# Layer-1 gate projection moved to a packed high/low weight layout, with the halves summed on the vector engine

A Trainium2 kernel in raw Bass, reviewed for correctness before it was run.

## The reference

~~~python
import math
import jax
import jax.numpy as jnp
from jax import lax
import numpy as np
D_MODEL = 1024
BATCH = 1
SEQ = 512
DEPTH = 2
RMS_EPS = 1e-6
ROPE_THETA = 500000.0
HEAD_DIM = 64
ROPE_DIMS = HEAD_DIM // 4
Q_BLOCK = 128
NEG_INF = -1e30
MLSTM_HEADS = 4
MLSTM_HEAD_DIM = D_MODEL // 2 // MLSTM_HEADS
MLSTM_W = MLSTM_HEADS * MLSTM_HEAD_DIM
MLSTM_CHUNK = 64
CONV_WIDTH = 4
DIFF_HEADS = 4
DIFF_HEAD_DIM = D_MODEL // 2 // DIFF_HEADS // 2
DIFF_W = DIFF_HEADS * 2 * DIFF_HEAD_DIM
NSA_HEADS = D_MODEL // HEAD_DIM
NSA_KV_HEADS = 4
NSA_HEAD_DIM = HEAD_DIM
NSA_Q_W = NSA_HEADS * NSA_HEAD_DIM
NSA_KV_W = NSA_KV_HEADS * NSA_HEAD_DIM
CMP_BLOCK = 32
CMP_STRIDE = 16
CMP_HIDDEN = 256
SEL_BLOCK = 64
N_SEL = 6
N_LOCAL = 2
WINDOW = 256
NSA_Q_BLOCK = 32
FORCE_SCORE = 1e4
FFN_HIDDEN = -(-8 * D_MODEL // (3 * 256)) * 256
EVEN_SPLITS = (2 * MLSTM_W, MLSTM_W, MLSTM_W, MLSTM_HEADS, MLSTM_HEADS, DIFF_W, DIFF_W, DIFF_W)
ODD_SPLITS = (NSA_Q_W,) + (NSA_KV_W,) * 6 + (3 * NSA_HEADS,)
kernel_name = "hybrid_mlstm_diffattn_nsa_swiglu"
def rmsnorm(x, g):
    xf = x.astype(jnp.float32)
    y = xf * lax.rsqrt(jnp.mean(xf * xf, axis=-1, keepdims=True) + RMS_EPS)
    return (y * g.astype(jnp.float32)).astype(x.dtype)
def split_cols(t, sizes):
    return jnp.split(t, np.cumsum(sizes)[:-1].tolist(), axis=-1)
def partial_rope(x, pos):
    half = ROPE_DIMS // 2
    inv_freq = ROPE_THETA ** (-jnp.arange(half, dtype=jnp.float32) / half)
    ang = pos.astype(jnp.float32)[:, None] * inv_freq[None, :]
    cos = jnp.cos(ang)[:, None, :]
    sin = jnp.sin(ang)[:, None, :]
    xr = x[..., :ROPE_DIMS].astype(jnp.float32)
    x1, x2 = xr[..., :half], xr[..., half:]
    rot = jnp.concatenate([x1 * cos - x2 * sin, x2 * cos + x1 * sin], axis=-1)
    return jnp.concatenate([rot.astype(x.dtype), x[..., ROPE_DIMS:]], axis=-1)
def causal_depthwise_conv(x, w):
    c = x.shape[-1]
    return lax.conv_general_dilated(
        x, w[:, None, :].astype(x.dtype), window_strides=(1,),
        padding=[(CONV_WIDTH - 1, 0)], dimension_numbers=("NWC", "WIO", "NWC"),
        feature_group_count=c)
def mlstm_chunkwise(q, k, v, log_i, log_f):
    B, H, S, dk = q.shape
    dv = v.shape[-1]
    L = MLSTM_CHUNK
    nc = S // L
    f32 = jnp.float32
    chunk = lambda t: jnp.moveaxis(t.astype(f32).reshape(B, H, nc, L, *t.shape[3:]), 2, 0)
    qc = chunk(q)
    kc = chunk(k) * (dk ** -0.5)
    vc = chunk(v)
    ic = chunk(log_i)
    bc = jnp.cumsum(chunk(log_f), axis=-1)
    causal = jnp.tril(jnp.ones((L, L), dtype=bool))
    def step(carry, inp):
        C, n, m = carry
        qt, kt, vt, bt, it = inp
        logw = jnp.where(causal, bt[..., :, None] - bt[..., None, :] + it[..., None, :], -jnp.inf)
        inter = bt + m[..., None]
        m_t = jnp.maximum(inter, jnp.max(logw, axis=-1))
        w_intra = jnp.exp(logw - m_t[..., None])
        w_inter = jnp.exp(inter - m_t)
        s = jnp.einsum('bhtd,bhsd->bhts', qt, kt) * w_intra
        num = jnp.einsum('bhts,bhsv->bhtv', s, vt) + w_inter[..., None] * jnp.einsum('bhvd,bhtd->bhtv', C, qt)
        den = jnp.sum(s, axis=-1) + w_inter * jnp.einsum('bhd,bhtd->bht', n, qt)
        h = num / jnp.maximum(jnp.abs(den), jnp.exp(-m_t))[..., None]
        b_last = bt[..., -1]
        g = b_last[..., None] - bt + it
        m_new = jnp.maximum(b_last + m, jnp.max(g, axis=-1))
        wk = jnp.exp(g - m_new[..., None])
        decay = jnp.exp(b_last + m - m_new)
        C_new = decay[..., None, None] * C + jnp.einsum('bhs,bhsv,bhsd->bhvd', wk, vt, kt)
        n_new = decay[..., None] * n + jnp.einsum('bhs,bhsd->bhd', wk, kt)
        return (C_new, n_new, m_new), h
    init = (jnp.zeros((B, H, dv, dk), f32), jnp.zeros((B, H, dk), f32), jnp.zeros((B, H), f32))
    _, hs = lax.scan(step, init, (qc, kc, vc, bc, ic))
    return hs.transpose(1, 0, 3, 2, 4).reshape(B, S, H, dv)
def diff_attention(q, k, v, lam):
    B, S, H, _, dk = q.shape
    nq = S // Q_BLOCK
    qb = jnp.moveaxis(q.reshape(B, nq, Q_BLOCK, H, 2, dk), 1, 0)
    kpos = jnp.arange(S)
    scale = dk ** -0.5
    def block(args):
        qi, start = args
        s = jnp.einsum('bqhjd,bkhjd->bhjqk', qi, k).astype(jnp.float32) * scale
        qpos = start + jnp.arange(Q_BLOCK)
        s = jnp.where(kpos[None, :] <= qpos[:, None], s, -jnp.inf)
        p = jax.nn.softmax(s, axis=-1)
        a = p[:, :, 0] - lam * p[:, :, 1]
        return jnp.einsum('bhqk,bkhv->bqhv', a.astype(v.dtype), v)
    out = lax.map(block, (qb, jnp.arange(nq) * Q_BLOCK))
    return jnp.moveaxis(out, 0, 1).reshape(B, S, H, v.shape[-1])
def mlstm_diff_mixer(y, pos, layer_idx, w_in, conv_w, b_igate, b_fgate, mlstm_norm,
                     lam_q1, lam_k1, lam_q2, lam_k2, diff_norm, w_out):
    B, S, _ = y.shape
    qk_m, v_m, o_m, i_pre, f_pre, q_d, k_d, v_d = split_cols(y @ w_in, EVEN_SPLITS)
    qk_m = jax.nn.silu(causal_depthwise_conv(qk_m, conv_w))
    q_m, k_m = jnp.split(qk_m, 2, axis=-1)
    heads = lambda t: t.reshape(B, S, MLSTM_HEADS, MLSTM_HEAD_DIM).transpose(0, 2, 1, 3)
    log_i = (i_pre + b_igate).astype(jnp.float32).transpose(0, 2, 1)
    log_f = jax.nn.log_sigmoid((f_pre + b_fgate).astype(jnp.float32)).transpose(0, 2, 1)
    h_m = mlstm_chunkwise(heads(q_m), heads(k_m), heads(v_m), log_i, log_f)
    h_m = rmsnorm(h_m, mlstm_norm).astype(y.dtype) * jax.nn.sigmoid(o_m).reshape(B, S, MLSTM_HEADS, MLSTM_HEAD_DIM)
    qd = partial_rope(q_d.reshape(B, S, 2 * DIFF_HEADS, DIFF_HEAD_DIM), pos).reshape(B, S, DIFF_HEADS, 2, DIFF_HEAD_DIM)
    kd = partial_rope(k_d.reshape(B, S, 2 * DIFF_HEADS, DIFF_HEAD_DIM), pos).reshape(B, S, DIFF_HEADS, 2, DIFF_HEAD_DIM)
    vd = v_d.reshape(B, S, DIFF_HEADS, 2 * DIFF_HEAD_DIM)
    lam_init = 0.8 - 0.6 * math.exp(-0.3 * layer_idx)
    lam = (jnp.exp(jnp.sum(lam_q1.astype(jnp.float32) * lam_k1.astype(jnp.float32)))
           - jnp.exp(jnp.sum(lam_q2.astype(jnp.float32) * lam_k2.astype(jnp.float32))) + lam_init)
    o_d = diff_attention(qd, kd, vd, lam)
    o_d = rmsnorm(o_d, diff_norm) * (1.0 - lam_init)
    mixed = jnp.concatenate([h_m.reshape(B, S, MLSTM_W), o_d.reshape(B, S, DIFF_W)], axis=-1)
    return mixed @ w_out
def compress_blocks(kv, pos_emb, w1, w2):
    B, S, G, d = kv.shape
    r = CMP_BLOCK // CMP_STRIDE
    n_chunks = S // CMP_STRIDE
    n_cmp = n_chunks - r + 1
    ch = kv.reshape(B, n_chunks, CMP_STRIDE, G, d)
    blocks = jnp.concatenate([ch[:, j:j + n_cmp] for j in range(r)], axis=2)
    blocks = blocks + pos_emb[None, None, :, None, :]
    flat = blocks.transpose(0, 1, 3, 2, 4).reshape(B, n_cmp, G, CMP_BLOCK * d)
    return jax.nn.silu(flat @ w1) @ w2
def selection_cover(seq):
    r = CMP_BLOCK // CMP_STRIDE
    n_cmp = seq // CMP_STRIDE - r + 1
    n_blk = seq // SEL_BLOCK
    cs = np.arange(n_cmp) * CMP_STRIDE
    bs = np.arange(n_blk) * SEL_BLOCK
    inter = np.minimum(cs[:, None] + CMP_BLOCK, bs[None, :] + SEL_BLOCK) - np.maximum(cs[:, None], bs[None, :])
    return jnp.asarray(np.clip(inter, 0, None) / CMP_BLOCK, dtype=jnp.float32)
def nsa_mixer(y, pos, w_in, cmp_pos_k, cmp_w1_k, cmp_w2_k, cmp_pos_v, cmp_w1_v, cmp_w2_v, b_gate, w_out):
    B, S, _ = y.shape
    G, HPG, d = NSA_KV_HEADS, NSA_HEADS // NSA_KV_HEADS, NSA_HEAD_DIM
    scale = d ** -0.5
    q, k_c, v_c, k_s, v_s, k_w, v_w, gate_pre = split_cols(y @ w_in, ODD_SPLITS)
    kvh = lambda t: t.reshape(B, S, G, d)
    q = q.reshape(B, S, NSA_HEADS, d)
    q_rot = partial_rope(q, pos)
    kc = compress_blocks(kvh(k_c), cmp_pos_k, cmp_w1_k, cmp_w2_k)
    vc = compress_blocks(kvh(v_c), cmp_pos_v, cmp_w1_v, cmp_w2_v)
    n_cmp = kc.shape[1]
    cmp_end = jnp.arange(n_cmp) * CMP_STRIDE + (CMP_BLOCK - 1)
    n_blk = S // SEL_BLOCK
    n_sel = min(N_SEL, n_blk)
    cover = selection_cover(S)
    k_blocks = partial_rope(kvh(k_s), pos).reshape(B, n_blk, SEL_BLOCK, G, d).transpose(0, 3, 1, 2, 4)
    v_blocks = kvh(v_s).reshape(B, n_blk, SEL_BLOCK, G, d).transpose(0, 3, 1, 2, 4)
    pad = ((0, 0), (WINDOW, 0), (0, 0), (0, 0))
    kw_pad = jnp.pad(partial_rope(kvh(k_w), pos), pad)
    vw_pad = jnp.pad(kvh(v_w), pad)
    gates = jax.nn.sigmoid(gate_pre.reshape(B, S, NSA_HEADS, 3) + b_gate).reshape(B, S, G, HPG, 3)
    bi = jnp.arange(B)[:, None, None, None]
    gi = jnp.arange(G)[None, :, None, None]
    jb = jnp.arange(n_blk)
    nq = S // NSA_Q_BLOCK
    Qb = NSA_Q_BLOCK
    to_blocks = lambda t: jnp.moveaxis(t.reshape(B, nq, Qb, G, HPG, t.shape[-1]), 1, 0)
    def block(args):
        qp, qr, g, start = args
        qpos = start + jnp.arange(Qb)
        s_c = jnp.einsum('bqghd,bngd->bghqn', qp, kc).astype(jnp.float32) * scale
        vis_c = cmp_end[None, :] <= qpos[:, None]
        p_c = jax.nn.softmax(jnp.where(vis_c, s_c, NEG_INF), axis=-1) * vis_c
        o_c = jnp.einsum('bghqn,bngd->bqghd', p_c.astype(vc.dtype), vc)
        imp = jnp.einsum('bghqn,nj->bgqj', p_c, cover)
        rel = (qpos // SEL_BLOCK)[:, None] - jb[None, :]
        forced = (jb[None, :] == 0) | ((rel >= 0) & (rel < N_LOCAL))
        score = jnp.where(rel >= 0, jnp.where(forced, FORCE_SCORE, imp), -1.0)
        _, idx = lax.top_k(score, n_sel)
        k_g = k_blocks[bi, gi, idx].reshape(B, G, Qb, n_sel * SEL_BLOCK, d)
        v_g = v_blocks[bi, gi, idx].reshape(B, G, Qb, n_sel * SEL_BLOCK, d)
        kp = (idx[..., None] * SEL_BLOCK + jnp.arange(SEL_BLOCK)).reshape(B, G, Qb, n_sel * SEL_BLOCK)
        mask_s = (kp <= qpos[None, None, :, None])[:, :, None]
        s_s = jnp.einsum('bqghd,bgqmd->bghqm', qr, k_g).astype(jnp.float32) * scale
        p_s = jax.nn.softmax(jnp.where(mask_s, s_s, NEG_INF), axis=-1)
        o_s = jnp.einsum('bghqm,bgqmd->bqghd', p_s.astype(v_g.dtype), v_g)
        kwin = lax.dynamic_slice_in_dim(kw_pad, start, WINDOW + Qb, axis=1)
        vwin = lax.dynamic_slice_in_dim(vw_pad, start, WINDOW + Qb, axis=1)
        kp_w = start - WINDOW + jnp.arange(WINDOW + Qb)
        dist = qpos[:, None] - kp_w[None, :]
        mask_w = (dist >= 0) & (dist < WINDOW) & (kp_w[None, :] >= 0)
        s_w = jnp.einsum('bqghd,bkgd->bghqk', qr, kwin).astype(jnp.float32) * scale
        p_w = jax.nn.softmax(jnp.where(mask_w, s_w, NEG_INF), axis=-1)
        o_w = jnp.einsum('bghqk,bkgd->bqghd', p_w.astype(vwin.dtype), vwin)
        return g[..., 0:1] * o_c + g[..., 1:2] * o_s + g[..., 2:3] * o_w
    out = lax.map(block, (to_blocks(q), to_blocks(q_rot), to_blocks(gates), jnp.arange(nq) * Qb))
    return jnp.moveaxis(out, 0, 1).reshape(B, S, NSA_Q_W) @ w_out
def swiglu_ffn(h, norm_g, w_gate, w_up, w_down):
    y = rmsnorm(h, norm_g)
    return (jax.nn.silu(y @ w_gate) * (y @ w_up)) @ w_down
def setup_inputs(seed: int = 0) -> dict:
    key = jax.random.key(seed)
    keys = iter(jax.random.split(key, 64))
    nrm = lambda shape, s: jax.random.normal(next(keys), shape, jnp.float32) * s
    gain = lambda shape: 1.0 + nrm(shape, 0.02)
    D = D_MODEL
    p0 = sum(EVEN_SPLITS)
    p1 = sum(ODD_SPLITS)
    d = NSA_HEAD_DIM
    return {
        "x": nrm((BATCH, SEQ, D), 1.0),
        "l0_mix_norm": gain((D,)),
        "l0_w_in": nrm((D, p0), D ** -0.5),
        "l0_conv_w": nrm((CONV_WIDTH, 2 * MLSTM_W), CONV_WIDTH ** -0.5),
        "l0_b_igate": nrm((MLSTM_HEADS,), 0.1),
        "l0_b_fgate": 3.0 + nrm((MLSTM_HEADS,), 0.5),
        "l0_mlstm_norm": gain((MLSTM_HEADS, MLSTM_HEAD_DIM)),
        "l0_lam_q1": nrm((DIFF_HEAD_DIM,), 0.1),
        "l0_lam_k1": nrm((DIFF_HEAD_DIM,), 0.1),
        "l0_lam_q2": nrm((DIFF_HEAD_DIM,), 0.1),
        "l0_lam_k2": nrm((DIFF_HEAD_DIM,), 0.1),
        "l0_diff_norm": gain((DIFF_HEADS, 2 * DIFF_HEAD_DIM)),
        "l0_w_out": nrm((MLSTM_W + DIFF_W, D), (MLSTM_W + DIFF_W) ** -0.5),
        "l0_ffn_norm": gain((D,)),
        "l0_w_gate": nrm((D, FFN_HIDDEN), D ** -0.5),
        "l0_w_up": nrm((D, FFN_HIDDEN), D ** -0.5),
        "l0_w_down": nrm((FFN_HIDDEN, D), FFN_HIDDEN ** -0.5),
        "l1_mix_norm": gain((D,)),
        "l1_w_in": nrm((D, p1), D ** -0.5),
        "l1_cmp_pos_k": nrm((CMP_BLOCK, d), 0.02),
        "l1_cmp_w1_k": nrm((CMP_BLOCK * d, CMP_HIDDEN), (CMP_BLOCK * d) ** -0.5),
        "l1_cmp_w2_k": nrm((CMP_HIDDEN, d), CMP_HIDDEN ** -0.5),
        "l1_cmp_pos_v": nrm((CMP_BLOCK, d), 0.02),
        "l1_cmp_w1_v": nrm((CMP_BLOCK * d, CMP_HIDDEN), (CMP_BLOCK * d) ** -0.5),
        "l1_cmp_w2_v": nrm((CMP_HIDDEN, d), CMP_HIDDEN ** -0.5),
        "l1_b_gate": nrm((NSA_HEADS, 3), 0.1),
        "l1_w_out": nrm((NSA_Q_W, D), NSA_Q_W ** -0.5),
        "l1_ffn_norm": gain((D,)),
        "l1_w_gate": nrm((D, FFN_HIDDEN), D ** -0.5),
        "l1_w_up": nrm((D, FFN_HIDDEN), D ** -0.5),
        "l1_w_down": nrm((FFN_HIDDEN, D), FFN_HIDDEN ** -0.5),
        "final_norm": gain((D,)),
    }
def reference(x, l0_mix_norm, l0_w_in, l0_conv_w, l0_b_igate, l0_b_fgate, l0_mlstm_norm,
              l0_lam_q1, l0_lam_k1, l0_lam_q2, l0_lam_k2, l0_diff_norm, l0_w_out,
              l0_ffn_norm, l0_w_gate, l0_w_up, l0_w_down,
              l1_mix_norm, l1_w_in, l1_cmp_pos_k, l1_cmp_w1_k, l1_cmp_w2_k,
              l1_cmp_pos_v, l1_cmp_w1_v, l1_cmp_w2_v, l1_b_gate, l1_w_out,
              l1_ffn_norm, l1_w_gate, l1_w_up, l1_w_down, final_norm):
    pos = jnp.arange(x.shape[1], dtype=jnp.int32)
    mix_norms = (l0_mix_norm, l1_mix_norm)
    mix_params = (
        (l0_w_in, l0_conv_w, l0_b_igate, l0_b_fgate, l0_mlstm_norm,
         l0_lam_q1, l0_lam_k1, l0_lam_q2, l0_lam_k2, l0_diff_norm, l0_w_out),
        (l1_w_in, l1_cmp_pos_k, l1_cmp_w1_k, l1_cmp_w2_k,
         l1_cmp_pos_v, l1_cmp_w1_v, l1_cmp_w2_v, l1_b_gate, l1_w_out),
    )
    ffn_params = (
        (l0_ffn_norm, l0_w_gate, l0_w_up, l0_w_down),
        (l1_ffn_norm, l1_w_gate, l1_w_up, l1_w_down),
    )
    h = x
    for layer in range(DEPTH):
        y = rmsnorm(h, mix_norms[layer])
        if layer % 2 == 0:
            h = h + mlstm_diff_mixer(y, pos, layer, *mix_params[layer])
        else:
            h = h + nsa_mixer(y, pos, *mix_params[layer])
        h = h + swiglu_ffn(h, *ffn_params[layer])
    return rmsnorm(h, final_norm)
_drawn_inputs = setup_inputs
def setup_inputs(seed=0):
    import zlib
    import numpy as np
    out = dict(_drawn_inputs(seed))
    spreads = {}
    factors = {'l0_b_igate': 64.0,
     'l0_mlstm_norm': 7.226,
     'l0_lam_k1': 97.92,
     'l0_lam_q2': 6.933,
     'l0_lam_k2': 8.0,
     'l0_diff_norm': 4.838,
     'l0_ffn_norm': 3.962,
     'l1_mix_norm': 8.0,
     'l1_cmp_pos_k': 8.0,
     'l1_cmp_pos_v': 63.36,
     'l1_b_gate': 5.958,
     'l1_ffn_norm': 14.546,
     'final_norm': 24.435,
     'l0_lam_q1': 12.935}
    for name, (base, spread) in spreads.items():
        noise = np.random.default_rng([zlib.crc32(name.encode()), seed]).standard_normal(out[name].shape)
        drawn = base * np.exp(spread * noise) if base else spread * noise
        out[name] = jnp.asarray(drawn.astype(out[name].dtype))
    for name, factor in factors.items():
        out[name] = (out[name] * factor).astype(out[name].dtype)
    return out
~~~

## The kernel before

This version passed the check below.

Parts that the change does not touch are left out, as marked.

~~~python
from contextlib import ExitStack
import concourse.bass as bass
from concourse import mybir
ALU = mybir.AluOpType
ACT = mybir.ActivationFunctionType
AX = mybir.AxisListType
F32 = mybir.dt.float32
F32R = mybir.dt.float32r
P = 128
D = 1024
T = 512
KT = D // P
TT = T // P
FFN = 2816
HT = FFN // P
HALF = HT // 2
EPS = 1e-6
BIG = 1e30
GROUPS, HEADS, HD = 4, 16, 64
NSEL = 6
NCMP, CPAD = 31, 32
CHUNKS = 16
CCOLS = GROUPS * NCMP
LAM_INIT = 0.2
UNIT = HALF * P
VMW = 4 * (P + 1)
MIXED = 9
RAW, SPL = 4, 2
ABANKS = 4
C_CONV, C_MLN, C_DFN, C_POSK, C_POSV, PROWS = 40, 72, 76, 80, 96, 112
GAIN = [0, 8, 16, 24, 32]
K_IDENT, K_ONES, K_ROPEC, K_ROPES, K_CAUSAL, K_WIN = 0, 128, 256, 768, 1280, 1792
K_CADD, K_VIS, K_TRI, K_SEL, K_KLT, K_SA, K_SB, K_HALF, K_END = 2176, 2304, 2336, 2464, 2976, 3040, 3048, 3056, 3088
# ... lines 34 to 76 left out
UNIT_LIST = (L0_UNITS + run("WO0", 8) + run("UP0", 2 * HT) + run("DN0", 16) + L1_UNITS
             + run("WO1", 8) + run("UP1", 2 * HT) + run("DN1", 16))
UNITS = len(UNIT_LIST)
AT = {unit: u for u, unit in enumerate(UNIT_LIST)}
FIRST = {name: AT[name, 0] for name, _ in UNIT_LIST}
HALVED = [u + 1 for u, (name, _) in enumerate(UNIT_LIST) if name in ("C1K", "C1V") and UNIT_LIST[u + 1][0] != "VSW"]
HALVED.append(AT["WO1", 2])
WIDTH = {"IF": KT * 8, "GT": KT * 48, "DN0": UNIT, "DN1": UNIT}
# ... lines 85 to 90 left out
TILES = ([("X", b) for b in range(8)] + [("PAR", 0)]
# ... lines 92 to 99 left out
SLOTS = 20
SLOT0 = AT["QD", 0]
DECAY_AT = (9, 15, 19, 23)
OUT_PARTS = [[slice(0, T)], [slice(0, T)], [slice(0, T // 2), slice(T // 2, T)], [slice(0, T)]]
SPREAD = (1, 2, 1, 0)
# ... lines 105 to 136 left out
BANK = plan_banks()
SWAP = [i + 8 if i < 8 else i - 8 if i < 16 else i for i in range(32)]
SET_ORDER = [(3, 1), (2, 1), (2, 0), (3, 0), (1, 1), (1, 0), (0, 1), (0, 0)]
NSETS = TT * 2 * HEADS
DUP_AT = [("KS", 1), ("KW", 0), ("KW", 1), ("Q", 0)]
CMP_FIRST = {("VC", 1): 0, ("KS", 0): 1, ("KS", 1): 4, ("KW", 0): 6, ("KW", 1): 10, ("Q", 0): 12, ("Q", 1): 16,
# ... lines 143 to 154 left out
BATCHES = NSETS // 8
def batch_tiles(b):
    return set_tiles(*set_of(8 * b)[0:2])
ROUNDS = []
# ... lines 159 to 161 left out
LAST_ROUND = [max(k for k, sets in enumerate(ROUNDS) if sets[0] // 8 == b) for b in range(BATCHES)]
# ... lines 163 to 182 left out
VALUE_STEPS = []
# ... lines 184 to 193 left out
END_ROUND = values_end(BATCHES - 1) + 1
TAKES = []
# ... lines 196 to 198 left out
FIRST_TAKE = [next(t for t, tiles in enumerate(TAKES) if tiles[0][0] // 8 == b) for b in range(BATCHES)]
LAST_TAKE = {n: t for t, tiles in enumerate(TAKES) for n, _ in tiles}
# ... lines 201 to 220 left out
ROWS_AT = {17: [(2, 0)], 18: [(2, 1)], 19: [(3, 0)], 20: [(3, 1)], 24: [(1, 0), (1, 1)]}
ROWS = [rows for _k in sorted(ROWS_AT) for rows in ROWS_AT[_k]] + [(0, 0), (0, 1)]
# ... lines 223 to 227 left out
TURNS = []
# ... lines 229 to 232 left out
TURN_AT = {turn: p for p, turn in enumerate(TURNS)}
# ... lines 234 to 238 left out
def trunk(nc, A, consts, out):
    with ExitStack() as ctx:
# ... lines 241 to 247 left out
        def S(name):
            if name not in sems:
                sems[name] = ctx.enter_context(nc.semaphore(name))
# ... lines 251 to 297 left out
        pT = [row(f"diff_probs_T{s}", 41 + s, 1) for s in range(2)]
        osb = [place(f"head_rows{s}", P, F32, arena + 4 * (43 * T + s * P)) for s in range(2)]
        osq = place("head_squares", P, F32, arena + 4 * (43 * T + 2 * P))
        mixh = [row("mix_high_m", 4, 4, F32R), row("mix_high_d", 21, 4, F32R)]
        mixl = [row("mix_low_m", 0, 4, F32R), row("mix_low_d", 17, 4, F32R)]
        xnat = row("x_rows", 29, 8)
        grow = row("gate_rows", 29, 8)
        rcos = [row("rinv_cos0", 3, 1), row("rinv_cos1", 14, 1)]
        rsin = [row("rinv_sin0", 7, 1), row("rinv_sin1", 15, 1)]
        kturn = row("key_turned", 13, 1)
        prow = row("param_rows", 37, 1)
        lamv = row("lam_vectors", 38, 1)
        xsq = row("x_squares", 39, 2)
        ipre, fpre = row("i_pre", 41, 1)[0:4, :], row("f_pre", 42, 1)[0:4, :]
        gsum, godd = row("gate_sums", 43, 1)[0:64, :], row("gate_odd", 40, 1)[0:64, :]
        Gh = row("ffn_high", 0, HT, F32R)
        Gl = row("ffn_low", HT, HT, F32R)
        qraw = row("q_raw", 0, 8)
        gpre = row("gate_pre", 31, 1)[0:48, :]
        selm = row("sel_mask", 0, 4)
        tk = row("topk_work", 4, 2)
        qrot = row("q_rot", 8, 8)
        ksd = row("k_sel_dup", 16, 4)
        kwd = row("k_win_dup", 20, 4)
        vsw = row("v_sel_win", 24, 4)
        oacc = row("o_rows", 28, 8)
        kvd = [row("k_cmp_dup", 28, 4), row("v_cmp_dup", 32, 4)]
        kph = row("cmp_in_high", 36, 4, F32R)
        kpl = row("cmp_in_low", 40, 4, F32R)
        sr = [row(f"score{s}", r, 1) for s, r in enumerate((6, 41, 7, 40, 36, 37, 38, 39))]
        eT = [place(f"probs_T{s}", 8 * T, F32, y_at + 4 * 8 * T * s) for s in range(2)]
        osum = [row(f"branch_sums{s}", 42 + s, 1) for s in range(2)]
        vcb = row("vc_blocks", 42, 2)
        vhid = [row(f"v_hidden{s}", 28 + s, 1) for s in range(2)]
        cT = [row(f"cmp_probs_T{i}", 36 + i, 1) for i in range(TT - 1)]
        cT.append(place(f"cmp_probs_T{TT - 1}", T, F32, y_at + 4 * 8 * T))
        hrow = row("hidden_rows", 30, 1)
# ... lines 335 to 337 left out
        abank = [ctx.enter_context(nc.psum_tensor(f"acc{b}", [P, T], F32)) for b in range(ABANKS)]
        aux = ctx.enter_context(nc.psum_tensor("aux", [P, 4, T], F32))
# ... lines 340 to 342 left out
        FIN = [[abank[2], abank[3]], [aux[:, 2, :], aux[:, 3, :]], [abank[1], aux[:, 1, :]], [abank[2], abank[3]]]
        SCORE = [aux[:, 0, :], aux[:, 1, :], abank[2][:, :], abank[3][:, :]]
        TURN = [aux[:, 2, :], aux[:, 3, :], abank[1][:, :]]
        TR = abank[2][:, 0:P]
        OUT = [abank[3][:, :], aux[:, 2, :]]
# ... lines 348 to 372 left out
        def tcol(m):
            return slice(m * T, (m + 1) * T)
        def bank_free(tile):
            return S(f"bank_free{BANK[tile][0]}")
        def wait_bank(eng, tile, it=0, per=0):
            n = BANK[tile][1]
            if n:
                eng.wait_ge(bank_free(tile), n + it * per)
        def wait_taken(eng, tile, it=0, per=0):
            eng.wait_ge(bank_free(tile), BANK[tile][1] + 1 + it * per)
        def wait_unit(eng, u, it=0, per=0):
            eng.wait_ge(S("unit_done"), u + 1 + it * per)
        def width(u):
            return WIDTH.get(stage_of(u)[0], KT * P)
        def load(eng, u, view, src, it=0, per=0):
            if u >= RAW:
                eng.wait_ge(S("split_low"), u - RAW + 1 + it * per)
            eng.dma_start(view, src).then_inc(S(f"raw_in{u % RAW}"), 16)
        def if_columns(w, side):
            return w[:, 0:KT * P].rearrange("p (k s g h) -> p k s g h", s=2, g=2, h=32)[:, :, side, :, 0:4]
        def split_high(act, u, it=0, per=0):
            if u >= UNITS:
                return
            w = width(u)
            act.wait_ge(S(f"raw_in{u % RAW}"), 16 * loads_in_slot(u) + it * (16 * per // RAW))
            if u in HALVED:
                act.wait_ge(S("half_read"), HALVED.index(u) + 1)
                act.activation(wh[u % SPL][:, 0:w // 2], raw[u % RAW][:, 0:w // 2], ACT.Copy)\
                    .then_inc(S("half_high"), 1)
                wait_unit(act, u - SPL)
                act.activation(wh[u % SPL][:, w // 2:w], raw[u % RAW][:, w // 2:w], ACT.Copy)\
                    .then_inc(S("split_high"), 1)
                return
            if u >= SPL:
                wait_unit(act, u - SPL, it, per)
            dst, src = wh[u % SPL][:, 0:w], raw[u % RAW][:, 0:w]
            if u == FIRST["IF"]:
                dst, src = if_columns(wh[u % SPL], 0), src.rearrange("p (k g h) -> p k g h", g=2, h=4)
            act.activation(dst, src, ACT.Copy).then_inc(S("split_high"), 1)
        def split_low(dve, u, it=0, per=0):
            if u >= UNITS:
                return
            w = width(u)
            if u in HALVED:
                dve.wait_ge(S("half_high"), HALVED.index(u) + 1)
                dve.tensor_tensor(wl[u % SPL][:, 0:w // 2], raw[u % RAW][:, 0:w // 2],
                                  wh[u % SPL][:, 0:w // 2].bitcast(F32), ALU.subtract)
                dve.wait_ge(S("split_high"), u + 1)
                dve.tensor_tensor(wl[u % SPL][:, w // 2:w], raw[u % RAW][:, w // 2:w],
                                  wh[u % SPL][:, w // 2:w].bitcast(F32), ALU.subtract).then_inc(S("split_low"), 1)
                return
            dve.wait_ge(S("split_high"), u + 1 + it * per)
            dst, src, high = wl[u % SPL][:, 0:w], raw[u % RAW][:, 0:w], wh[u % SPL][:, 0:w]
            if u == FIRST["IF"]:
                dst, high = if_columns(wh[u % SPL], 1), if_columns(wh[u % SPL], 0)
                src = src.rearrange("p (k g h) -> p k g h", g=2, h=4)
            dve.tensor_tensor(dst, src, high.bitcast(F32), ALU.subtract).then_inc(S("split_low"), 1)
        def cmp_view(v, c):
            return kvd[v].rearrange("p (g t) -> p g t", t=T)[:, :, 2 * c:2 * c + 16 * (NCMP - 1) + 1:16]
        def turn_bank(turn):
            return TURN[TURN_AT[turn] % 3]
        def scores_at(n):
            c, w = score_column(n), batch_tiles(n // 8) * P
            return SCORE[score_bank(n)][:, c:c + w]
        def probs_at(n):
            c, w = probs_column(n), batch_tiles(n // 8) * P
            return sr[n % 8][:, c:c + w]
        def take_probs(eng, t):
            b = TAKES[t][0][0] // 8
            eng.wait_ge(S("s_turned"), t + 1)
            if b >= 2:
                eng.wait_ge(S("s_sum"), b - 1)
            dst, src = eT[b % 2][:, tcol(t - FIRST_TAKE[b])], turn_bank(("probs", t))
            if on_act(t):
                eng.activation(dst, src, ACT.Copy).then_inc(S("probs_by_act"), 1)
            else:
                eng.tensor_copy(dst, src).then_inc(S("probs_by_dve"), 1)
        def wait_probs(eng, t):
            eng.wait_ge(S("probs_by_act" if on_act(t) else "probs_by_dve"), taken_before(t))
# ... lines 452 to 535 left out
        def _(pe):
            def mm3(o, ah, al, bh, bl, first, last):
                pe.matmul(o, ah, bh, start=first, stop=False)
                pe.matmul(o, ah, bl, start=False, stop=False)
                return pe.matmul(o, al, bh, start=False, stop=last)
            def unit_split(u, it=0, per=0):
                pe.wait_ge(S("split_low"), u + 1 + it * per)
            def late_low_unit(u, tile):
# ... lines 544 to 550 left out
                for k in range(KT):
                    mm = pe.matmul(ps(tile)[:, :], wl[s][:, col(k)], yh[:, tcol(k)], start=False, stop=(k == KT - 1))
                    if k == 3 and u + SPL in HALVED:
                        mm.then_inc(S("half_read"), 1)
                mm.then_inc(S("unit_done"), 1)
            def feature_unit(u, tile, y_ready=None, it=0, per=0, uses=0, mid=None, source=None):
                s = u % SPL
# ... lines 558 to 563 left out
                for k in range(KT):
# ... lines 565 to 570 left out
                    if k == 3 and u + SPL in HALVED:
                        mm.then_inc(S("half_read"), 1)
                mm.then_inc(S("unit_done"), 1)
            def token_unit(u, tiles, j, fresh=False, behind=None):
                s = u % SPL
                pe.wait_ge(S("split_high"), u + 1)
                for i, tile in enumerate(tiles):
# ... lines 578 to 592 left out
                    if i == TT - 1:
                        mm.then_inc(S("unit_done"), 1)
                    elif u == AT["VSW", 3]:
                        mm.then_inc(S("rows_done"), 1)
# ... lines 597 to 606 left out
                                          grow[0:4, 5 * T + t * P:5 * T + (t + 1) * P], ident[0:4, 0:4])
                    mm.then_inc(S("gate_cols"), 1)
                else:
                    if i == 3:
                        pe.wait_ge(S("negM_taken"), 1)
                    pe.matmul(aux[:, SPREAD[i - 1], :], kc[:, K_SEL + (i - 1) * P:K_SEL + i * P],
                              grow[:, 6 * T:7 * T], start=True, stop=True).then_inc(S("negM_rows"), 1)
            def gate_unit(u, tile):
                s = u % SPL
                unit_split(u)
                wait_bank(pe, tile)
                for k in range(KT):
                    both, high = wh[s][:, col(k)], wh[s][:, k * P:k * P + 64]
                    if k:
                        pe.matmul(ps(tile)[0:64, :], high, yl[:, tcol(k)], start=False, stop=False)
                    mm = pe.matmul(ps(tile)[:, :], both, yh[:, tcol(k)], start=(k == 0), stop=(k == KT - 1))
                    if k == 0:
                        pe.matmul(ps(tile)[0:64, :], high, yl[:, tcol(k)], start=False, stop=False)
                mm.then_inc(S("unit_done"), 1)
            def narrow_unit(u, tile, n):
                s = u % SPL
                unit_split(u)
                wait_bank(pe, tile)
                for k in range(KT):
                    mm = mm3(ps(tile)[0:n, :], wh[s][:, k * n:(k + 1) * n], wl[s][:, k * n:(k + 1) * n],
                             yh[:, tcol(k)], yl[:, tcol(k)], k == 0, k == KT - 1)
                mm.then_inc(S("unit_done"), 1)
            def norm_columns(n):
                pe.wait_ge(S("sq_sum"), 9 * n)
                for i in range(TT):
                    mm = pe.matmul(aux[:, 0, 2 * i:2 * i + 2], tmp[0][:, col(i)], ones[:, 0:2], start=True, stop=True)
                mm.then_inc(S("norm_cols"), 1)
            def norm_rows(n):
                pe.wait_ge(S("norm_diag"), n + 1)
                pe.matmul(aux[:, 1, :], ones, tmp[3][:, 0:T], start=True, stop=True).then_inc(S("norm_rows"), 1)
            def warm(count):
                for w in range(count):
                    pe.matmul(aux[:, 0, 0:256], tmp[3][:, 0:P], tmp[3][:, 0:256], start=True, stop=True)
            def features_in(q):
                for m in (2 * q, 2 * q + 1):
                    pe.wait_ge(S("x_first" if m == 0 else f"x_in{q}"), 16)
                    wait_bank(pe, ("X", m))
                    for i in range(TT):
                        f = i * D + m * P
                        mm = pe.transpose(ps(("X", m))[:, col(i)], xnat[:, f:f + P], ident)
                    mm.then_inc(S("x_turned"), 1)
            def first_products(j, kk):
# ... lines 654 to 673 left out
                if kk == 1:
                    last.then_inc(S("unit_done"), 1)
            pe.wait_ge(S("warm_in"), 1)
            warm(4)
# ... lines 678 to 783 left out
            def mixed_unit(c):
                unit_split(FIRST["WO0"] + c)
                wait_bank(pe, ("WO0", c))
                for k in range(KT):
                    mm = mixed_product(c, k, k == 0, k == KT - 1)
                mm.then_inc(S("unit_done"), 1)
            unit_split(FIRST["WO0"])
            wait_bank(pe, ("WO0", 0))
# ... lines 792 to 801 left out
            pe.wait_ge(S("mix_low"), MIXED)
            mixed_product(0, 3, False, True).then_inc(S("unit_done"), 1)
            for k in (0, 1, 2):
                mixed_product(1, k, False, False)
            mixed_product(1, 3, False, True).then_inc(S("unit_done"), 1)
            for c in range(2, 8):
                mixed_unit(c)
            def ffn(layer):
# ... lines 810 to 821 left out
                def down_unit(c, it):
# ... lines 823 to 827 left out
                    for k in range(HALF):
                        g = tcol(half * HALF + k)
                        mm = mm3(ps(tile)[:, :], wh[u % SPL][:, col(k)], wl[u % SPL][:, col(k)],
                                 Gh[:, g], Gl[:, g], half == 0 and k == 0, half == 1 and k == HALF - 1)
                    mm.then_inc(S("unit_done"), 1)
                with pe.Fori(0, 4 - layer) as it:
                    for c in range(4):
# ... lines 835 to 900 left out
            def hidden_unit(name, j):
# ... lines 902 to 913 left out
                for cc in range(4):
                    c = 4 * j + cc
                    w, rows = col(cc, 256), slice(c * CCOLS, (c + 1) * CCOLS)
                    mm = pe.matmul(out, kph[:, rows], wl[u % SPL][:, w], start=False, stop=(c == CHUNKS - 1))
                mm.then_inc(S("unit_done"), 1)
            def hidden_turn(name):
                v = name == "C1V"
# ... lines 921 to 929 left out
            feature_unit(AT["KW", 1], ("KW", 1))
            for m in range(3):
                feature_unit(AT["Q", m], ("Q", m))
                hidden_unit("C1K", m + 1)
            feature_unit(AT["Q", 3], ("Q", 3))
            hidden_turn("C1K")
            feature_unit(AT["Q", 4], ("Q", 4))
            pe.wait_ge(S("hidden_in"), 1)
            pe.wait_ge(S("pads"), 1)
            pe.wait_ge(S("small_in"), 13 * 16)
            wait_bank(pe, ("KCD", 0))
            for hc in range(2):
                mm = pe.matmul(ps(("KCD", 0))[:, 0:P], w2k[:, col(hc)], hid[:, col(hc)],
                               start=(hc == 0), stop=(hc == 1))
            mm.then_inc(S("kc_product"), 1)
            for j in range(3):
                hidden_unit("C1V", j)
                feature_unit(AT["Q", 5 + j], ("Q", 5 + j))
            narrow_unit(FIRST["GT"], ("GT", 0), 48)
            def cmp_scores(i, pairs=range(HEADS // 2)):
                if i == 0:
                    wait_taken(pe, ("KCD", 0))
                    wait_taken(pe, ("Q", 7))
                if i >= 2:
                    pe.wait_ge(S("c_masked"), i - 1)
                for m in pairs:
                    q = slice(m * T + i * P, m * T + (i + 1) * P)
                    mm = pe.matmul(aux[:, i % 2, col(m, 2 * CPAD)], qraw[:, q], kcd[:, col(m // 2, 2 * CPAD)],
                                   start=True, stop=True)
                if pairs.stop == HEADS // 2:
                    mm.then_inc(S("c_scores"), 1)
            def cmp_turn(i):
                pe.wait_ge(S("c_probs"), i + 1)
                if i >= 1:
                    pe.wait_ge(S("c_probsT"), i)
                for g in range(GROUPS):
                    mm = pe.transpose(aux[:, 2, col(g)], tmp[i % 2][:, col(g)], ident)
# ... lines 967 to 976 left out
                                   start=True, stop=True)
                    if g % 2:
                        mm.then_inc(S("c_sum"), 1)
            def set_scores(n):
                i, win, h = set_of(n)
                keys = set_keys(i, win)
                a = slice(64 * (h % 2), 64 * (h % 2) + 64)
                if n >= 4:
                    pe.wait_ge(S("s_max"), maxima_before(n))
                elif n >= 2:
                    for k in range(4):
                        wait_taken(pe, ("VSW", k))
                else:
                    pe.wait_ge(S("c_masked"), TT)
                k = (kwd if win else ksd)[a, (h // 4) * T + keys.start:(h // 4) * T + keys.stop]
                q = slice((h // 2) * T + i * P, (h // 2) * T + (i + 1) * P)
                pe.matmul(scores_at(n), qrot[a, q], k, start=True, stop=True).then_inc(S("s_scores"), 1)
            def hidden_and_gates_turn():
                wait_taken(pe, ("GT", 0))
                for i in range(TT):
                    mm = pe.transpose(aux[:, 3, 256 + 48 * i:304 + 48 * i], gpre[:, col(i)], ident[0:48, 0:48])
                mm.then_inc(S("gates_turned"), 1)
                hidden_turn("C1V")
            def compressed_values(groups):
                if groups.start == 0:
                    pe.wait_ge(S("hidden_in"), 3)
                    pe.wait_ge(S("gates_added"), 1)
                for g in groups:
                    for hc in range(2):
                        mm = pe.matmul(aux[:, 3, col(g, HD)], vhid[hc][:, col(g)], w2v[:, col(hc, HD)],
                                       start=(hc == 0), stop=(hc == 1))
                if groups.stop == GROUPS:
                    mm.then_inc(S("vc_product"), 1)
            def first_set_scores():
                pe.wait_ge(S("dup_done"), 4)
                pe.wait_ge(S("rope_done"), 60)
                set_scores(0)
# ... lines 1014 to 1139 left out
            pe.wait_ge(S("mix_low"), MIXED + 8)
            half_unit(0, 0, range(4, KT)).then_inc(S("unit_done"), 1)
            half_unit(1, 0, range(KT)).then_inc(S("unit_done"), 1)
            u = FIRST["WO1"]
            for m in range(2, 8):
# ... lines 1145 to 1147 left out
        def _(act):
# ... lines 1149 to 1155 left out
            def norm_rows(n):
                act.wait_ge(S("norm_rows"), n + 1)
                act.activation(rinv, aux[:, 1, :], ACT.Copy).then_inc(S("rinv"), 1)
            def taken_scaled(dst, tile, i):
                act.activation(dst, ps(tile)[:, :], ACT.Copy, scale=rcol[:, i:i + 1]).then_inc(bank_free(tile), 1)
            act.dma_start(prow[0:8, 0:P], A["l0_mix_norm"].rearrange("(m p) -> m p", p=P)).then_inc(S("gain_in"), 16)
            def odd_taken(q):
                m = 2 * q + 1
                act.wait_ge(S("x_turned"), m + 1)
                act.activation(hT[:, tcol(m)], ps(("X", m))[:, :], ACT.Copy).then_inc(bank_free(("X", m)), 1)
            def first_high(m):
                wait_taken(act, ("X", m))
                norm_y(0, m)
            act.wait_ge(S("w_first"), 16)
            act.activation(wh[0][:, 0:T], raw[0][:, 0:T], ACT.Copy).then_inc(S("first_high"), 1)
            act.wait_ge(S("first_gain"), 1)
            act.wait_ge(S("x_turned"), 1)
# ... lines 1173 to 1176 left out
            act.wait_ge(S("raw_in0"), 16)
            act.activation(wh[0][:, T:2 * T], raw[0][:, T:2 * T], ACT.Copy).then_inc(S("split_high"), 1)
            split_high(act, 1)
            odd_taken(1)
# ... lines 1181 to 1199 left out
            def post(u):
                name, j = stage_of(u)
                if name in ("VM", "VD") and j == 3:
                    wait_unit(act, u)
                    for i in (0, 2):
                        act.activation(v_dst(name, i), ps((name, i))[:, :].rearrange("p (h n) -> p h n", n=P), ACT.Copy,
                                       scale=rcol[:, i:i + 1]).then_inc(bank_free((name, i)), 1)
                    if name == "VM":
                        act.wait_ge(S("negM_rows"), 4)
# ... lines 1209 to 1234 left out
                elif name in ("Q", "KS", "KW", "VC"):
# ... lines 1236 to 1240 left out
                    if (name, j) == ("Q", 4):
                        act.wait_ge(S("kc_product"), 1)
                        kc_pairs = kcd.rearrange("p (g n) -> p g n", n=2 * CPAD)
                        for a in range(2):
# ... lines 1245 to 1247 left out
                            o = act.activation(kc_pairs[half, :, col(a, CPAD)],
                                               ps(("KCD", 0))[half, 0:P].rearrange("p (g n) -> p g n", n=CPAD), ACT.Copy)
                        o.then_inc(bank_free(("KCD", 0)), 1)
                    for e in cmp_entries((name, j)):
                        cmp_high(e)
# ... lines 1253 to 1451 left out
            def take_sums(b):
                if b >= 2:
                    act.wait_ge(S("sums_turned"), b - 1)
                act.wait_ge(S("s_sum"), b + 1)
                act.activation(osum[b % 2], ps(("OB", b))[:, :], ACT.Copy).then_inc(bank_free(("OB", b)), 1)
            def set_exp(n):
                b = n // 8
# ... lines 1459 to 1503 left out
        def _(dve):
# ... lines 1505 to 1510 left out
            def mean_square(n):
# ... lines 1512 to 1515 left out
                else:
                    dve.wait_ge(S("norm_cols"), n)
                    src = aux[:, 0, 0:8].rearrange("p (i w) -> p i w", w=2)[:, :, 0]
                dve.tensor_scalar(msq, src, 1.0 / D, EPS, ALU.mult, ALU.add).then_inc(S("msq"), 1)
            def norm_diag(n):
                dve.wait_ge(S("rcol"), n + 1)
                dve.tensor_tensor(tmp[3][:, 0:T].rearrange("p (i t) -> p i t", t=P),
                                  ident.unsqueeze(1).to_broadcast([P, TT, P]),
                                  rcol.unsqueeze(2).to_broadcast([P, TT, P]), ALU.mult).then_inc(S("norm_diag"), 1)
            def take(dst, tile, it=0, per=0, lo=0, hi=P, cols=slice(0, T)):
                return dve.tensor_tensor(dst, ps(tile)[lo:hi, cols], rinv[lo:hi, cols], ALU.mult)
            def even_taken(q):
                m = 2 * q
                dve.wait_ge(S("x_turned"), m + 1)
                dve.tensor_copy(hT[:, tcol(m)], ps(("X", m))[:, :]).then_inc(bank_free(("X", m)), 1)
            def first_low(m):
                wait_taken(dve, ("X", m))
# ... lines 1533 to 1557 left out
            dve.wait_ge(S("par_turned"), 1)
            dve.tensor_copy(par[:, 8:PROWS], ps(("PAR", 0))[:, 8:PROWS]).then_inc(bank_free(("PAR", 0)), 1)
            wait_taken(dve, ("PAR", 0))
            dve.tensor_scalar(par[:, C_MLN:C_DFN], par[:, C_MLN:C_DFN], EPS ** -0.5, None, ALU.mult)
# ... lines 1562 to 1583 left out
            def lam_full():
                dve.wait_ge(S("lam_exps"), 1)
                dve.tensor_scalar(neglam[:, 0:1], lame[:, 1:2], lame[:, 0:1], -LAM_INIT, ALU.subtract, ALU.add)\
                   .then_inc(S("neglam"), 1)
            def rope_swap(r, src):
                dve.stream_shuffle(tmp[2 + r % 2][:, 0:T], src, SWAP).then_inc(S("swapped"), 1)
            def rope_steps(r, src, dst, entries):
                s, a, b = S("rope_done"), tmp[r % 2][:, 0:T], tmp[2 + r % 2][:, 0:T]
                entries = list(entries)
# ... lines 1593 to 1595 left out
                dve.wait_ge(S("swapped"), r + 1)
                dve.tensor_tensor(a, src, ropec, ALU.mult).then_inc(s, 1)
                dve.tensor_tensor(b, b, ropes, ALU.mult).then_inc(s, 1)
                for e in entries[1:2]:
                    cmp_low(e)
                dve.wait_ge(s, 3 * r + 2)
                dve.tensor_tensor(dst, a, b, ALU.add).then_inc(s, 1)
                for e in entries[2:]:
                    cmp_low(e)
            def scaled_angles(layer):
                dve.tensor_tensor(rcos[layer], ropec, rinv, ALU.mult).then_inc(S("angles"), 1)
                dve.tensor_tensor(rsin[layer], ropes, rinv, ALU.mult).then_inc(S("angles"), 1)
            def rotated(r, layer, tile, dst, turned, entries=()):
                s, b, entries = S("rope_done"), tmp[2 + r % 2][:, 0:T], list(entries)
                dve.wait_ge(S("angles"), 2 * layer + 2)
                dve.tensor_tensor(b, ps(tile)[:, :], rsin[layer], ALU.mult).then_inc(S("sin_part"), 1)
                dve.tensor_tensor(dst, ps(tile)[:, :], rcos[layer], ALU.mult).then_inc(bank_free(tile), 1)
                dve.wait_ge(S("sin_part"), r + 1)
                dve.stream_shuffle(turned, b, SWAP).then_inc(S("swapped"), 1)
# ... lines 1615 to 1617 left out
                wait_taken(dve, tile)
                dve.tensor_tensor(dst, dst, turned, ALU.subtract).then_inc(s, 3)
                for e in entries[1:]:
                    cmp_low(e)
            def post(u):
# ... lines 1623 to 1625 left out
                elif name == "IF":
# ... lines 1627 to 1629 left out
                    dve.tensor_tensor(godd, ps(("IF", 0))[64:128, :], rinv[64:128, :], ALU.mult)\
                       .then_inc(bank_free(("IF", 0)), 1)
                    wait_taken(dve, ("IF", 0))
                    dve.scalar_tensor_tensor(out=fpre, in0=gsum[32:36, :], scalar=bif[32:36, 1:2], in1=godd[32:36, :],
# ... lines 1634 to 1644 left out
                elif name in ("VM", "VD") and j == 3:
                    wait_unit(dve, u)
                    for i in (1, 3):
                        dve.tensor_scalar(v_dst(name, i), ps((name, i))[:, :].rearrange("p (h n) -> p h n", n=P),
                                          rcol[:, i:i + 1], None, ALU.mult).then_inc(bank_free((name, i)), 1)
                elif name == "VSW":
                    if j == 0:
# ... lines 1652 to 1679 left out
                elif name == "Q":
                    wait_unit(dve, u)
                    r = 12 + j
                    take(qraw[:, tcol(j)], ("Q", j)).then_inc(bank_free(("Q", j)), 1)
                    wait_taken(dve, ("Q", j))
                    dve.wait_ge(S("rope_done"), 3 * r)
# ... lines 1686 to 1688 left out
                elif name in ("KC", "VC"):
                    wait_unit(dve, u)
                    if name == "KC" and j == 0:
                        mean_square(2)
                        norm_diag(2)
                        dve.wait_ge(S("rinv"), 3)
                    dst = kvd[name == "VC"]
                    for g in range(2):
                        rows_ = slice(64 * g, 64 * g + 64)
                        for half in range(2):
                            o = dve.tensor_tensor(dst[64 * half:64 * half + 64,
                                                      (2 * j + g) * T:(2 * j + g + 1) * T - half],
                                                  ps((name, j))[rows_, half:T], rinv[rows_, half:T], ALU.mult)
                    o.then_inc(bank_free((name, j)), 1)
                    if (name, j) == ("VC", 0):
                        scaled_angles(1)
                    for e in cmp_entries((name, j)):
                        cmp_low(e)
                elif name == "GT":
                    wait_unit(dve, u)
                    take(gpre, ("GT", 0), hi=48).then_inc(bank_free(("GT", 0)), 1)
                    dve.wait_ge(S("rope_done"), 57)
                    cmp_shift(0)
                elif name == "C1V" and j == 3:
                    wait_unit(dve, u)
                    dve.memset(vcb, 0.0).then_inc(S("vc_zero"), 1)
                    cmp_probs(0)
                    dve.wait_ge(S("rope_done"), 60)
                    cmp_shift(1)
                elif name in ("WO0", "WO1"):
                    wait_unit(dve, u)
                    dve.tensor_tensor(hT[:, tcol(j)], ps((name, j))[:, :], hT[:, tcol(j)], ALU.add)\
                       .then_inc(bank_free((name, j)), 1)
                    norm_low(1 + 2 * int(name[2]), j)
                    if j == 7:
                        split_low(dve, u + SPL)
            def token_take(u, dst):
                name, _ = stage_of(u)
                dve.wait_ge(S("rows_done"), 2)
                for i in (1, 3):
                    if i == 3:
                        wait_unit(dve, u)
                    dve.tensor_scalar(dst[:, tcol(i)], ps((name, i))[:, :], rcol[:, i:i + 1], None, ALU.mult)\
                       .then_inc(bank_free((name, i)), 1)
            def cmp_shift(i):
                x3 = tmp[i % 2][:, 0:T].rearrange("p (h n) -> p h n", n=CPAD)
# ... lines 1735 to 1785 left out
            def ffn_post(layer, t, c, it=0):
# ... lines 1787 to 1789 left out
                if c == 0:
                    if t >= 2:
                        dve.wait_ge(S("ffn_prod"), n - 1 + it * 2)
                    take(tmp[2 * (t % 2)][:, 0:T], tile).then_inc(bank_free(tile), 1)
                    if t >= 1:
                        ffn_low(layer, t - 1, it)
                else:
                    take(tmp[2 * (t % 2) + 1][:, 0:T], tile).then_inc(bank_free(tile), 1)
            def ffn_low(layer, t, it=0):
                dve.wait_ge(S("ffn_high"), HT * layer + t + 1 + it * 2)
                dve.tensor_tensor(Gl[:, tile_at(t, it)], tmp[2 * (t % 2) + 1][:, 0:T],
                                  Gh[:, tile_at(t, it)].bitcast(F32), ALU.subtract).then_inc(S("ffn_low"), 1)
            def down_post(layer, m, it=0):
                wait_unit(dve, FIRST[f"DN{layer}"] + 2 * m + 1, it, 4)
                tile = (f"DN{layer}", m)
                dve.tensor_tensor(hT[:, tile_at(m, it, 2)], ps(tile)[:, :], hT[:, tile_at(m, it, 2)], ALU.add)\
                   .then_inc(bank_free(tile), 1)
                if layer == 0:
                    norm_low(2, m, it)
# ... lines 1809 to 1914 left out
            for s in range(SLOTS):
# ... lines 1916 to 1925 left out
                elif name == "QK":
                    q = s - 8
                    if q < 2:
                        dve.wait_ge(S("rope_done"), 21 + 3 * q)
                        dve.memset(tmp[q][:, 0:3], 0.0).then_inc(S("cin_pad"), 1)
                    take(tmp[q % 2][:, 3:3 + T], (name, j)).then_inc(bank_free((name, j)), 1)
                else:
                    take(so[:, tcol(j)], (name, j)).then_inc(bank_free((name, j)), 1)
                if e >= 0:
                    work(e)
# ... lines 1936 to 2019 left out
            def cmp_out(i):
                dve.wait_ge(S("gates"), 1)
                for half in range(2):
# ... lines 2023 to 2025 left out
                    dve.tensor_tensor(oacc[:, i * D + half * T:i * D + (half + 1) * T].rearrange("p (h d) -> p h d", d=HD),
                                      ps(tile)[:, :].rearrange("p (h d) -> p h d", d=HD),
                                      g.unsqueeze(2).to_broadcast([P, 8, HD]), ALU.mult).then_inc(bank_free(tile), 1)
            def set_max(n):
                i, win, h = set_of(n)
# ... lines 2031 to 2252 left out
_INS = ['x', 'l0_mix_norm', 'l0_w_in', 'l0_conv_w', 'l0_b_igate', 'l0_b_fgate', 'l0_mlstm_norm', 'l0_lam_q1',
# ... lines 2254 to 2257 left out
def kernel(**inputs):
# ... lines 2259 to 2264 left out
    for name in _INS:
        a = _np.ascontiguousarray(inputs[name])
        arrays[f"in_{name}_dram"] = a
        aps[name] = nc.dram_tensor(f"in_{name}_dram", a.shape, _mybir.dt.from_np(a.dtype), kind="ExternalInput").ap()
    arrays["shape_consts_dram"] = shape_constants()
    consts = nc.dram_tensor("shape_consts_dram", (P, K_END), _mybir.dt.float32, kind="ExternalInput").ap()
    out = nc.dram_tensor("out_0_dram", (1, T, D), _mybir.dt.float32, kind="ExternalOutput").ap()
# ... lines 2272 to 2275 left out
~~~

## The change

The NSA gate projection has only 48 output columns, so its three-product split left most of the array idle. The change packs the high part of each weight block into columns 0 to 47 of a 128-column block and the low part into columns 64 to 111. One matmul against `yh` then yields both products, and a second 64-column matmul adds the high part times `yl`, through the `gate_unit` that the layer-0 gates already use. The vector engine scales the two row groups, adds them into `gpre` after the first score shift, and signals the sum to the tensor engine.

~~~diff
--- before.py
+++ after.py
@@ -312,9 +312,9 @@
         gsum, godd = row("gate_sums", 43, 1)[0:64, :], row("gate_odd", 40, 1)[0:64, :]
         Gh = row("ffn_high", 0, HT, F32R)
         Gl = row("ffn_low", HT, HT, F32R)
         qraw = row("q_raw", 0, 8)
-        gpre = row("gate_pre", 31, 1)[0:48, :]
+        gpre, glow = row("gate_pre", 31, 1)[0:48, :], row("gate_low_part", 24, 1)[0:48, :]
         selm = row("sel_mask", 0, 4)
         tk = row("topk_work", 4, 2)
         qrot = row("q_rot", 8, 8)
         ksd = row("k_sel_dup", 16, 4)
@@ -389,8 +389,10 @@
                 eng.wait_ge(S("split_low"), u - RAW + 1 + it * per)
             eng.dma_start(view, src).then_inc(S(f"raw_in{u % RAW}"), 16)
         def if_columns(w, side):
             return w[:, 0:KT * P].rearrange("p (k s g h) -> p k s g h", s=2, g=2, h=32)[:, :, side, :, 0:4]
+        def gate_columns(w, side):
+            return w[:, 0:KT * P].rearrange("p (k s n) -> p k s n", s=2, n=64)[:, :, side, 0:48]
         def split_high(act, u, it=0, per=0):
             if u >= UNITS:
                 return
             w = width(u)
@@ -407,8 +409,10 @@
                 wait_unit(act, u - SPL, it, per)
             dst, src = wh[u % SPL][:, 0:w], raw[u % RAW][:, 0:w]
             if u == FIRST["IF"]:
                 dst, src = if_columns(wh[u % SPL], 0), src.rearrange("p (k g h) -> p k g h", g=2, h=4)
+            if u == FIRST["GT"]:
+                dst, src = gate_columns(wh[u % SPL], 0), src.rearrange("p (k n) -> p k n", n=48)
             act.activation(dst, src, ACT.Copy).then_inc(S("split_high"), 1)
         def split_low(dve, u, it=0, per=0):
             if u >= UNITS:
                 return
@@ -425,8 +429,11 @@
             dst, src, high = wl[u % SPL][:, 0:w], raw[u % RAW][:, 0:w], wh[u % SPL][:, 0:w]
             if u == FIRST["IF"]:
                 dst, high = if_columns(wh[u % SPL], 1), if_columns(wh[u % SPL], 0)
                 src = src.rearrange("p (k g h) -> p k g h", g=2, h=4)
+            if u == FIRST["GT"]:
+                dst, high = gate_columns(wh[u % SPL], 1), gate_columns(wh[u % SPL], 0)
+                src = src.rearrange("p (k n) -> p k n", n=48)
             dve.tensor_tensor(dst, src, high.bitcast(F32), ALU.subtract).then_inc(S("split_low"), 1)
         def cmp_view(v, c):
             return kvd[v].rearrange("p (g t) -> p g t", t=T)[:, :, 2 * c:2 * c + 16 * (NCMP - 1) + 1:16]
         def turn_bank(turn):
@@ -621,16 +628,8 @@
                         pe.matmul(ps(tile)[0:64, :], high, yl[:, tcol(k)], start=False, stop=False)
                     mm = pe.matmul(ps(tile)[:, :], both, yh[:, tcol(k)], start=(k == 0), stop=(k == KT - 1))
                     if k == 0:
                         pe.matmul(ps(tile)[0:64, :], high, yl[:, tcol(k)], start=False, stop=False)
-                mm.then_inc(S("unit_done"), 1)
-            def narrow_unit(u, tile, n):
-                s = u % SPL
-                unit_split(u)
-                wait_bank(pe, tile)
-                for k in range(KT):
-                    mm = mm3(ps(tile)[0:n, :], wh[s][:, k * n:(k + 1) * n], wl[s][:, k * n:(k + 1) * n],
-                             yh[:, tcol(k)], yl[:, tcol(k)], k == 0, k == KT - 1)
                 mm.then_inc(S("unit_done"), 1)
             def norm_columns(n):
                 pe.wait_ge(S("sq_sum"), 9 * n)
                 for i in range(TT):
@@ -944,9 +943,9 @@
             mm.then_inc(S("kc_product"), 1)
             for j in range(3):
                 hidden_unit("C1V", j)
                 feature_unit(AT["Q", 5 + j], ("Q", 5 + j))
-            narrow_unit(FIRST["GT"], ("GT", 0), 48)
+            gate_unit(FIRST["GT"], ("GT", 0))
             def cmp_scores(i, pairs=range(HEADS // 2)):
                 if i == 0:
                     wait_taken(pe, ("KCD", 0))
                     wait_taken(pe, ("Q", 7))
@@ -991,9 +990,9 @@
                 k = (kwd if win else ksd)[a, (h // 4) * T + keys.start:(h // 4) * T + keys.stop]
                 q = slice((h // 2) * T + i * P, (h // 2) * T + (i + 1) * P)
                 pe.matmul(scores_at(n), qrot[a, q], k, start=True, stop=True).then_inc(S("s_scores"), 1)
             def hidden_and_gates_turn():
-                wait_taken(pe, ("GT", 0))
+                pe.wait_ge(S("gate_sum"), 1)
                 for i in range(TT):
                     mm = pe.transpose(aux[:, 3, 256 + 48 * i:304 + 48 * i], gpre[:, col(i)], ident[0:48, 0:48])
                 mm.then_inc(S("gates_turned"), 1)
                 hidden_turn("C1V")
@@ -1705,11 +1704,14 @@
                     for e in cmp_entries((name, j)):
                         cmp_low(e)
                 elif name == "GT":
                     wait_unit(dve, u)
-                    take(gpre, ("GT", 0), hi=48).then_inc(bank_free(("GT", 0)), 1)
+                    take(gpre, ("GT", 0), hi=48)
                     dve.wait_ge(S("rope_done"), 57)
                     cmp_shift(0)
+                    take(glow, ("GT", 0), lo=64, hi=112).then_inc(bank_free(("GT", 0)), 1)
+                    wait_taken(dve, ("GT", 0))
+                    dve.tensor_tensor(gpre, gpre, glow, ALU.add).then_inc(S("gate_sum"), 1)
                 elif name == "C1V" and j == 3:
                     wait_unit(dve, u)
                     dve.memset(vcb, 0.0).then_inc(S("vc_zero"), 1)
                     cmp_probs(0)
~~~

## The check

The check is the build for the chip, then a run in the instruction-level simulator with its race detector on. The run must end, and the outputs must be finite and agree with the reference within bounds. The ways it can end:

A. it passes
B. a data race: two accesses to the same memory (SBUF, PSUM or DRAM) that nothing orders, a PSUM bank conflict among them
C. a semaphore race: a wait that different increments can meet, or an increment or clear that is not ordered with a wait and can change what the wait sees
D. deadlock or hang: instructions wait on each other for ever, whether the build finds the cycle, the simulator stops, or the run times out
E. NaN or inf turns up in an output or on the way
F. wrong values: finite, but they differ from the reference by more than the check allows
G. a read of memory that was never written or still holds another tile's data, or an access out of bounds
H. the build refuses the kernel: no space, an operand or instruction that the hardware rules do not allow, or a check of the builder such as low-precision accumulation
I. the chip stops the program with an error

## The review, before the run

**Weight layout.** `width(GT)` is 8·48 = 384, so `src` becomes [P, 8, 48]. `gate_columns` views 1024 columns as 8 × 2 × 64 and keeps 0:48, which is also [P, 8, 48]. `gate_unit` reads `wh[s][:, col(k)]` (128 wide) and `wh[s][:, k * P:k * P + 64]`, so the strides agree. The bitcast of a strided view is the form that `if_columns` already uses.

**Stale columns.** Columns 48:64 and 112:128 of each block are never written for GT. From the PE order C1V2, Q7, GT, the slot last held C1V2, whose width is the default 1024. Those bytes are therefore written and finite, and they feed only rows 48:64 and 112:128, which nobody reads.

**`wh` hazards.** The low part now lands in `wh` instead of `wl`. ACT writes the slot after `wait_unit(act, u - SPL, it, per)`. DVE waits for `split_high` u+1, and PE waits for `split_low` u+1 in `unit_split`. Unit u+2 waits for GT's `unit_done`. GT follows Q7, so it is not in `HALVED`, and the early-half path does not touch it.

**PSUM group.** The first matmul starts on all 128 rows. The `yl` products accumulate on rows 0:64 with `start=False`, and the last `both` matmul stops the group. The result is high·yh + high·yl in rows 0:48 and low·yh in rows 64:112. These are the same three terms as `mm3`.

**DVE operands.** The second take reads PSUM and `rinv` at partitions 64:112 and writes partitions 0:48. A 48-row access from 64 fits, and the IF path makes the same move with 64 rows. The final add has both SBUF inputs starting at partition 0, so the Trainium skill's VectorE rule about inputs in different quadrants is met.

**`gpre` and the bank.** The first take has no increment. The second take, later on the same in-order engine, increments `bank_free`, and `wait_taken(dve, ("GT", 0))` precedes the add. PE now waits for `gate_sum` ≥ 1, which has one visible increment. That wait is stronger than the old one, because the bank release comes before the add. The next tile in the bank still goes through `wait_bank`.

**`glow` in row 24.** It shares bytes with `vsw[:, 0:T]`.
- Earlier tenants of the row (`mix_high_d`, `Gl`) are layer-0 data, finished many units before.
- If the K rotation or duplication used these rows, it ended by Q0. ACT's `split_high` of GT comes after that and orders it before the write.
- The next writer is the VSW drain. It needs PE to finish rows of VSW3, hence DVE's `split_low` for VSW3, which follows the gate add in DVE order.

**Rows 31 and `rinv`.** The first write of `gpre` stands at the same point as before. `rinv` is not rewritten until the next norm.

**Deadlock: the place deserving the least trust.** `bank_free` for GT and `gate_sum` now come after `cmp_shift(0)`, which presumably waits for `c_scores` ≥ 1. If PE reached `hidden_and_gates_turn`, or a VSW tile in GT's bank, before `cmp_scores(0)`, the two engines would lock. The call order is in omitted lines.
- `cmp_scores(0)` itself needs only KCD and Q7, both released independently of GT.
- `hidden_turn("C1V")` needs C1V3. DVE handles `cmp_shift(0)` in the GT post, before the C1V3 post, which suggests, but does not show, that the scores precede the turn.
- C1V3 accumulates into a bank opened by C1V0 and does not need GT's bank.
- If DVE's `split_low` for VSW0 follows the GT post, VSW0 already could not finish before those scores.

**Names.** The removed `narrow_unit` has no other visible caller. A hidden semaphore also called `gate_sum` would let PE through early, but none is visible. One extra semaphore should fit.

**Numerics.** Scaling each half by `rinv` before adding changes only fp32 rounding.

Chances: A 87%, B 4%, C 1%, D 4%, E 0.5%, F 1.5%, G 1%, H 1%, I 0%.

Forecast: A

## The result

The version passed the check. It also gave the right result on a Trainium2 chip.

## Which parts matter

Each of these was run through the same check:

- the change without its part at lines 625 to 632 (from `mm.then_inc(S("unit_done"), 1)`) of the kernel before: passed the check
- the change without its part at lines 995 to 1712 (from `wait_taken(pe, ("GT", 0))`) of the kernel before: passed the check

## Why

**The packed block.** `width(GT)` is 8 × 48 = 384. `src` becomes [P, 8, 48], and `gate_columns` gives the same shape out of 8 × 2 × 64 = 1024 columns. The high part sits at columns 0:48 of each 128-column block and the low part at 64:112. `gate_unit` reads exactly those blocks through `wh[s][:, col(k)]` and `wh[s][:, k * P:k * P + 64]`. Columns 48:64 and 112:128 keep older bytes, but they reach only rows 48:64 and 112:128, which no `take` reads.

**The PSUM group.** In `gate_unit` the first matmul is the 128-row one, with `start=(k == 0)`. Every 64-row product follows it with `start=False`, and the last 128-row matmul closes the group. Had the 64-row product opened the group, rows 64:128 would not have been started. By the Trainium skill's PSUM page, their first matmul would then have added onto old data wherever the written-bits were set. The unit issues two matmuls per k, 16 in all, where `narrow_unit` issued 24.

**The sum on the vector engine.** The first `take` writes `gpre` with no increment. The second, later on the same engine, writes `glow` and releases the bank. `wait_taken(dve, ("GT", 0))` stands before the add. Without that wait, nothing but queue order would stand between the add and the `glow` it reads. The skill's VectorE page measures such reads as stale. PE waits for `gate_sum`, which in the code shown only the add raises. Had PE kept the old `wait_taken`, the transposes could have read `gpre` before or during the add.

**The moved release.** The GT bank release and `gate_sum` now come after `cmp_shift(0)`. The waiters are PE at `pe.wait_ge(S("gate_sum"), 1)` and, through `wait_bank`, any later tile in GT's bank. DVE holds that increment until it has passed `cmp_shift(0)`, whose body is left out and presumably needs the first compressed scores. If it does, this is safe only if PE issues `cmp_scores(0)` before it reaches such a wait. `cmp_scores(0)` itself waits only for KCD and Q7. The call order is left out, but the run ended, so no cycle exists.

**Row 24.** `glow` shares bytes with the first columns of `vsw`. Much of the ordering against the `vsw` writers lies in left-out lines. The race detector reported nothing.

**What the runs with a part left out decide.** Keeping the unused `narrow_unit` passes, so its removal is inert. Dropping the PE wait and the DVE sum also passes. That version keeps the packed weights but reads only rows 0:48, so `gpre` lacks low·yh altogether. The later release and the `gate_sum` chain are therefore not needed for a pass, and the check's bounds do not notice the missing low product.

The check thus says little about whether rows 64:112 are added correctly. That rests on reading the code: the block layout, `lo=64, hi=112`, and the matching `rinv` rows. Whether the change saves time is not run. A version that keeps the sum but lacks `wait_taken(dve, ("GT", 0))` is not run either.

## On a chip

The version gave the right result on a Trainium2 chip, though nothing here shows that this comparison would notice a missing low product. Two hazards measured on silicon bear on the change, a stale same-engine read of `glow` (the VectorE page) and written-bits left by earlier work (the PSUM page); the code guards against both with `wait_taken(dve, ("GT", 0))` and with the 128-row matmul that starts the group. How the chip rounds float32r is shown nowhere here.

## The review in hindsight

The forecast was right. The deciding step was the deadlock count: it saw that the release and `gate_sum` had moved behind `cmp_shift(0)`, then noted that `cmp_scores(0)` "needs only KCD and Q7, both released independently of GT". It also closed the `glow` read by naming the `wait_taken` before the add. It marked the call order as unseen instead of assuming it away.

One real gap lies in the numerics. The review says the three terms are the same as in `mm3` and then considers only rounding. It does not ask whether the check could see an error in the low term. The run without the sum passed with low·yh missing, so a small mistake confined to rows 64:112 might not have shown as wrong values.

## What to carry to other kernels

When a product is split into high and low parts, a passing comparison may not prove that the low part arrives: here a run without it passed too. Check the low term by its layout, row range and scale in the code. When a release or a signal moves behind another step on the same engine, list what that step waits for and confirm that each supplier provides it without waiting for that release or signal; where the waiting engine supplies it, that has to come earlier in its own order. When one accumulation group mixes row widths, check that the matmul that starts it covers every row that the others write.
